# A change to a kernel

A Trainium2 kernel in raw Bass. Each change is traced through the code before it is run; then its result is given, and at the end why.

## The inputs

From the reference program:

~~~python
D_MODEL = 1024
BATCH = 1
SEQ = 128
DEPTH = 2
DEC_BATCH = 1
DEC_SEQ = 512
PAST_LEN = 128
GRID_W = 64
N_MIXERS = 2
N_DA = (DEPTH + 1) // 2
N_MLA = DEPTH // 2
DA_HEADS = 8
DA_HEAD_DIM = 64
DA_V_DIM = 2 * DA_HEAD_DIM
MLA_HEADS = 16
MLA_Q_LORA = 512
MLA_KV_LORA = 256
MLA_NOPE = 64
MLA_ROPE = 32
MLA_QK_DIM = MLA_NOPE + MLA_ROPE
MLA_V_DIM = 64
PEER_HEADS = 8
PEER_N_KEYS = 128
PEER_N_EXPERTS = PEER_N_KEYS * PEER_N_KEYS
PEER_KEY_DIM = 256
PEER_HALF = PEER_KEY_DIM // 2
PEER_TOPK = 16
Q_BLOCK = 128
TOK_BLOCK = 128
ROPE_BASE = 10000.0
EPS = 1e-6
kernel_name = "hybrid_diffattn_mla_peer_prefix_dit_step"
~~~

The reference program's inputs, by name, type and shape:

~~~text
x_prompt: float32 [1, 128, 1024]
x_sample: float32 [1, 512, 1024]
cache_da_k: float32 [1, 1, 128, 16, 64]
cache_da_v: float32 [1, 1, 128, 8, 128]
cache_mla_ckv: float32 [1, 1, 128, 256]
cache_mla_kpe: float32 [1, 1, 128, 32]
c: float32 [1, 1024]
c_ctx: float32 [1024]
norm1: float32 [2, 1024]
norm2: float32 [2, 1024]
ada_w: float32 [2, 1024, 6144]
ada_b: float32 [2, 6144]
da_wq: float32 [1, 1024, 1024]
da_wk: float32 [1, 1024, 1024]
da_wv: float32 [1, 1024, 1024]
da_wo: float32 [1, 1024, 1024]
da_q_norm: float32 [1, 64]
da_k_norm: float32 [1, 64]
da_lq1: float32 [1, 64]
da_lk1: float32 [1, 64]
da_lq2: float32 [1, 64]
da_lk2: float32 [1, 64]
da_subln: float32 [1, 128]
mla_wdq: float32 [1, 1024, 512]
mla_qa_norm: float32 [1, 512]
mla_wuq: float32 [1, 512, 1536]
mla_wdkv: float32 [1, 1024, 288]
mla_kv_norm: float32 [1, 256]
mla_wukv: float32 [1, 256, 2048]
mla_q_norm: float32 [1, 96]
mla_k_norm: float32 [1, 96]
mla_wo: float32 [1, 1024, 1024]
peer_wq: float32 [2, 1024, 2048]
peer_keys: float32 [2, 8, 2, 128, 128]
peer_u: float32 [2, 16384, 1024]
peer_v: float32 [2, 16384, 1024]
~~~

## The kernel

This version passes the check below. Parts that the changes do not touch are left out, as marked.

~~~python
from contextlib import ExitStack
import numpy as np
import concourse.bass as bass
from concourse import mybir
F32 = mybir.dt.float32
F32R = mybir.dt.float32r
U32 = mybir.dt.uint32
ALU = mybir.AluOpType
ACT = mybir.ActivationFunctionType
AX = mybir.AxisListType.X
P = 128
D = 1024
DC = D // P
TS, TP, TC = 512, 128, 128
T = TS + TP
TK = T + TC
SEG = ((0, 0, TS), (1, TS, T))
EPS = 1e-6
HDA, DDA, VDA = 8, 64, 128
HM, DN, DR, DV = 16, 64, 32, 64
DQ = DN + DR
GH = HM // 2
# ... lines 23 to 28 left out
TB = T // P
BT = 32
TD = 3 * P
GB = (3, 4)
# ... lines 33 to 43 stand in the diff
    def sem(name):
        if name not in sems:
            sems[name] = es.enter_context(nc.semaphore(name))
        return sems[name]
    def sb(stack, name, shape, dt=F32):
        return stack.enter_context(nc.sbuf_tensor(name, shape, dt))
    xT = sb(es, "xT", [P, DC, T])
    hT = sb(es, "hT", [P, DC, T])
    mod = sb(es, "mod", [P, 2, 48, 2])
    ada_b = sb(es, "ada_b", [P, 2, 48])
    c_in = sb(es, "c_in", [P, DC, 2])
    c_silu = sb(es, "c_silu", [P, DC, 2])
    norms = sb(es, "norms", [P, 4, DC])
    gains = sb(es, "gains", [P, 16])
# ... lines 58 to 64 left out
    ring = sb(es, "ring", [P, SLOTS, 4096])
    ps = es.enter_context(nc.psum_tensor("ps", [P, 8, 512], F32))
    ones, ident, rot_da, rot_mla, place = (consts[:, k, :] for k in range(5))
    def bank2(b, n=T, p=P):
        return ps[0:p, b:b + 2, :].rearrange("p a n -> p (a n)")[:, 0:n]
# ... lines 70 to 73 left out
    def chunk_in(e, j):
        e.wait_ge(sem(f"chunk_in{j % SLOTS}"), 16 * (j // SLOTS + 1))
    def load_chunk(sp, ring, j, read):
# ... lines 77 to 154 stand in the diff
            @block.scalar
            def _(act):
                for k in range(DC):
                    act.activation(sq[:, k, :], xT[:, k, :], ACT.Square).then_inc(sem(n + "sq"), 1)
                act.wait_ge(sem(n + "mm"), 1)
                act.activation(sq[:, 0, :], bank2(0), ACT.Sqrt, bias=eps[:], scale=1.0 / D).then_inc(sem(n + "sd"), 1)
                for k in range(DC):
                    for c, a, b in SEG:
                        act.wait_ge(sem(n + "v"), 1 + 2 * k + c + 1)
                        act.activation(hT[:, k, a:b], hT[:, k, a:b], ACT.Identity,
                                       bias=mod[:, l, 24 * half + k, c:c + 1])
            @block.tensor
            def _(pe):
                for k in range(DC):
                    pe.wait_ge(sem(n + "sq"), k + 1)
                    mm = product(pe, bank2(0), ones, sq[:, k, :], k == 0, k == DC - 1)
                mm.then_inc(sem(n + "mm"), 1)
            @block.vector
            def _(v):
                v.wait_ge(sem(n + "sd"), 1)
                v.reciprocal(sq[:, 1, :], sq[:, 0, :]).then_inc(sem(n + "v"), 1)
                v.wait_ge(sem(n + "v"), 1)
                for k in range(DC):
                    for c, a, b in SEG:
# ... lines 179 to 186 stand in the diff
                sp.dma_start(cos[:], inp["cos_da"]).then_inc(sem("da_in"), 16)
# ... lines 188 to 199 stand in the diff
                sp.dma_start(outs["da_v"], V[:, 4, :]).then_inc(sem("stored"), 16)
# ... lines 201 to 213 stand in the diff
                        pe.wait_ge(sem("qk_a"), 2 * (i - 1))
                    w = ring[:, j % SLOTS, :].rearrange("p (c n) -> p c n", c=DC)
                    for dc in range(DC):
                        mm = product(pe, bank2(2 * (i % 2)), w[:, dc, (i % 4) * P:(i % 4 + 1) * P], hT[:, dc, :],
                                     dc == 0, dc == DC - 1)
# ... lines 219 to 234 stand in the diff
                    mm.then_inc(sem("v_mm"), 1)
                pe.wait_ge(sem("v_copied"), 10)
                pe.wait_ge(sem("rs_v"), 2)
                for i in range(16):
                    which, nb = divmod(i, 8)
# ... lines 240 to 242 left out
                    t = (qT, kT)[which]
# ... lines 244 to 247 left out
            def _(act):
                for i in range(16):
                    which, nb = divmod(i, 8)
                    act.wait_ge(sem("qk_mm"), i + 1)
                    act.activation((qT, kT)[which][:, nb, 0:T], bank2(2 * (i % 2)), ACT.Identity,
                                   scale=gains[:, which:which + 1]).then_inc(sem("qk_a"), 1)
                    if i >= 2:
                        act.wait_ge(sem("sq_mm"), i - 1)
                    act.activation(scr[:, 1 + i % 2, :], bank2(2 * (i % 2)), ACT.Square).then_inc(sem("qk_a"), 1)
                for which in range(2):
                    act.wait_ge(sem("sq_mm"), 8 * (which + 1))
                    act.activation(scr[0:16, 4 + which, :], bank2(4 + 2 * which, T, 16), ACT.Sqrt,
                                   bias=eps[0:16], scale=1.0 / DDA).then_inc(sem("sd_a"), 1)
                for i in range(10):
# ... lines 262 to 269 stand in the diff
                v.wait_ge(sem("da_in"), 64)
                n = 0
                for i in range(16):
                    which, nb = divmod(i, 8)
                    b = 4 * (i % 2)
                    t = (qT, kT)[which][:, nb, 0:T]
                    turned = scr[:, 1 + i % 2, :]
                    v.wait_ge(sem("rot_mm"), i + 1)
                    v.tensor_tensor(turned, bank2(b), sin[:, 0:T], ALU.mult).then_inc(sem("rot_v"), 1)
                    v.tensor_tensor(t, t, cos[:, 0:T], ALU.mult).then_inc(sem("rot_v"), 1)
                    n += 2
                    v.wait_ge(sem("rot_v"), n)
                    v.tensor_tensor(t, t, turned, ALU.add).then_inc(sem("rot_v"), 1)
                    n += 1
                    v.wait_ge(sem("rot_v"), n)
                    v.tensor_tensor(t, t, bank2(b + 2), ALU.mult).then_inc(sem("rot_v"), 1)
                    n += 1
    def diff_attention(qT, kT, V, oT, pr, pT):
# ... lines 288 to 291 left out
        with nc.Block() as block:
# ... lines 293 to 334 left out
            def _(v):
                s = sem("da_w")
                for w, (hd, qb) in enumerate(items):
                    n, k0 = width(qb), 8 * w
                    z = small[:, 16 * (w % 2):16 * (w % 2) + 16]
                    for c in range(2):
                        v.wait_ge(sem("da_s"), 2 * w + c + 1)
                        v.tensor_reduce(z[:, c:c + 1], bank2(2 * c, n), AX, ALU.max).then_inc(s, 1)
                        v.wait_ge(s, k0 + 2 * c + 1)
                        v.tensor_scalar(z[:, 2 + c:3 + c], z[:, c:c + 1], -scale, None, ALU.mult).then_inc(s, 1)
                    v.wait_ge(sem("da_exp"), 2 * w + 2)
                    v.reciprocal(z[:, 6:8], z[:, 4:6]).then_inc(s, 1)
                    v.wait_ge(s, k0 + 5)
                    v.tensor_tensor(z[:, 8:9], z[:, 7:8], lam[:, 4:5], ALU.mult).then_inc(s, 1)
                    p0, p1 = pr[:, w % 2, 0, 0:n], pr[:, w % 2, 1, 0:n]
                    v.tensor_scalar(p0, p0, z[:, 6:7], None, ALU.mult).then_inc(s, 1)
                    v.wait_ge(s, k0 + 7)
                    v.scalar_tensor_tensor(p0, p1, z[:, 8:9], p0, ALU.mult, ALU.add).then_inc(s, 1)
            @block.scalar
            def _(act):
# ... lines 355 to 364 left out
                def copies(w):
# ... lines 366 to 370 left out
                    act.copy(pT[:, w % 2, 0:n], bank2(4, n)).then_inc(sem("da_pT"), 1)
                def results(w):
                    hd, qb = items[w]
                    act.wait_ge(sem("da_pv"), w + 1)
                    act.copy(oT[:, hd, qb * P:(qb + 1) * P], ps[:, 6 + w % 2, 0:P]).then_inc(sem("da_o"), 1)
# ... lines 376 to 385 left out
            def _(act):
                for h in range(HDA):
                    if h >= 2:
                        act.wait_ge(sem("sub_mm"), h - 1)
                    act.activation(scr[:, 1 + h % 2, :], oT[:, h, :], ACT.Square).then_inc(sem("sub_sq"), 1)
                act.wait_ge(sem("sub_mm"), HDA)
                act.activation(scr[0:16, 0, :], bank2(0, T, 16), ACT.Sqrt, bias=eps[0:16], scale=1.0 / VDA)\
                   .then_inc(sem("sub_sd"), 1)
            @block.tensor
            def _(pe):
                for h in range(HDA):
                    pe.wait_ge(sem("sub_sq"), h + 1)
                    product(pe, bank2(0, T, 16), ind[:, 1, h, :], scr[:, 1 + h % 2, :], h == 0, h == HDA - 1)\
                        .then_inc(sem("sub_mm"), 1)
                pe.wait_ge(sem("sub_v"), 1)
                for h in range(HDA):
                    if h >= 3:
                        pe.wait_ge(sem("sub_v"), h - 1)
                    product(pe, bank2(2 + 2 * (h % 3)), indT[:, 1, h, :], scr[0:16, 3, :], True, True)\
                        .then_inc(sem("sub_bc"), 1)
            @block.vector
            def _(v):
                v.wait_ge(sem("sub_sd"), 1)
                v.reciprocal(scr[0:16, 3, :], scr[0:16, 0, :]).then_inc(sem("sub_v"), 1)
                for h in range(HDA):
                    v.wait_ge(sem("sub_bc"), h + 1)
                    v.scalar_tensor_tensor(oT[:, h, :], oT[:, h, :], gains[:, 2:3], bank2(2 + 2 * (h % 3)),
                                           ALU.mult, ALU.mult).then_inc(sem("sub_v"), 1)
    def out_product(l, ring, oT, j0, nxt):
        n = f"wo{l}_"
        with nc.Block() as block:
            @block.sync
            def _(sp):
                read = {j0 + c: (sem(n + "mm"), 4 * (c + 1)) for c in range(2)}
                for j in nxt:
                    load_chunk(sp, ring, j, read)
            @block.tensor
            def _(pe):
                for nb in range(DC):
                    j = j0 + nb // 4
                    if nb % 4 == 0:
                        chunk_in(pe, j)
                    if nb >= 4:
                        pe.wait_ge(sem(n + "v"), 2 * (nb - 3))
                    w = ring[:, j % SLOTS, :].rearrange("p (c n) -> p c n", c=DC)
                    for c in range(DC):
                        mm = product(pe, bank2(2 * (nb % 4)), w[:, c, (nb % 4) * P:(nb % 4 + 1) * P], oT[:, c, :],
                                     c == 0, c == DC - 1)
                    mm.then_inc(sem(n + "mm"), 1)
            @block.vector
            def _(v):
                for nb in range(DC):
                    v.wait_ge(sem(n + "mm"), nb + 1)
                    for c, a, b in SEG:
                        v.scalar_tensor_tensor(xT[:, nb, a:b], bank2(2 * (nb % 4))[:, a:b], mod[:, l, 16 + nb, c:c + 1],
                                               xT[:, nb, a:b], ALU.mult, ALU.add).then_inc(sem(n + "v"), 1)
    def mla_compress(ring, cqT, ckvT, kpeT, cos, sin, scr):
        parts = [("q", nb) for nb in range(4)] + [("kv", nb) for nb in range(3)]
        with nc.Block() as block:
            @block.sync
            def _(sp):
                sp.dma_start(cos[:], inp["cos_mla"]).then_inc(sem("mla_in"), 16)
                sp.dma_start(sin[:], inp["sin_mla"]).then_inc(sem("mla_in"), 16)
                sp.dma_start(ckvT[:, :, T:TK], inp["cache_ckv"]).then_inc(sem("mla_in"), 16)
                sp.dma_start(kpeT[:, T:TK], inp["cache_kpe"]).then_inc(sem("mla_in"), 16)
                read = {J_WDQ: (sem("cmp_mm"), 4), J_WDKV: (sem("cmp_mm"), 7)}
                load_chunk(sp, ring, J_GROUP, read)
                load_chunk(sp, ring, J_GROUP + 1, read)
                load_chunk(sp, ring, J_GROUP + 2, read)
                sp.wait_ge(sem("cmp_v"), 2 + 4 + 2)
                sp.dma_start(outs["ckv"], ckvT[:, :, TS:T]).then_inc(sem("stored"), 16)
                sp.wait_ge(sem("cmp_a"), 2 * 6 + 1)
                sp.dma_start(outs["kpe"], kpeT[:, TS:T]).then_inc(sem("stored"), 16)
                sp.wait_ge(sem("stored"), 64)
                sp.wait_ge(sem("mla_in"), 80)
            @block.tensor
            def _(pe):
                def squares(i):
                    which, nb = parts[i]
# ... lines 465 to 482 left out
            def _(act):
                for i, (which, nb) in enumerate(parts):
                    act.wait_ge(sem("cmp_mm"), i + 1)
                    src = bank2(2 * (i % 2))
                    if i == 6:
                        act.copy(kpeT[:, 0:T], bank2(0, T, DR)).then_inc(sem("cmp_a"), 1)
                        continue
                    dst = cqT[:, nb, :] if which == "q" else ckvT[:, nb, 0:T]
                    g = 3 + nb if which == "q" else 7 + nb
                    act.activation(dst, src, ACT.Identity, scale=gains[:, g:g + 1]).then_inc(sem("cmp_a"), 1)
                    if i >= 2:
                        act.wait_ge(sem("cmp_sq"), i - 1)
                    act.activation(scr[:, 1 + i % 2, :], src, ACT.Square).then_inc(sem("cmp_a"), 1)
                act.wait_ge(sem("cmp_sq"), 6)
                act.activation(scr[:, 0, :], bank2(4), ACT.Sqrt, bias=eps[:], scale=1.0 / QL).then_inc(sem("cmp_sd"), 1)
                act.activation(scr[:, 3, :], bank2(6), ACT.Sqrt, bias=eps[:], scale=1.0 / KL).then_inc(sem("cmp_sd"), 1)
            @block.vector
            def _(v):
                s = sem("cmp_v")
                v.wait_ge(sem("cmp_sd"), 2)
                v.reciprocal(scr[:, 0, :], scr[:, 0, :]).then_inc(s, 1)
                v.reciprocal(scr[:, 3, :], scr[:, 3, :]).then_inc(s, 1)
                v.wait_ge(s, 2)
                for nb in range(2):
                    v.tensor_tensor(ckvT[:, nb, 0:T], ckvT[:, nb, 0:T], scr[:, 3, :], ALU.mult).then_inc(s, 1)
                for nb in range(4):
                    v.tensor_tensor(cqT[:, nb, :], cqT[:, nb, :], scr[:, 0, :], ALU.mult).then_inc(s, 1)
    def mla_heads(g, ring, indT, cqT, ckvT, kpeT, qT, kT, V, cos, sin, scr, xk):
# ... lines 511 to 517 left out
        with nc.Block() as block:
            @block.sync
            def _(sp):
                if g == 0:
                    load_chunk(sp, ring, J_GROUP + 3, {J_GROUP: (sem(n + "mm"), GH)})
                else:
                    load_chunk(sp, ring, J_WO1, {})
                    load_chunk(sp, ring, J_WO1 + 1, {J_GROUP + 2: (sem(n + "mm"), GH)})
# ... lines 526 to 545 left out
                    mm.then_inc(sem(n + "mm"), 1)
# ... lines 547 to 571 left out
                    act.wait_ge(sem(n + "mm"), i + 1)
# ... lines 573 to 586 left out
            def _(v):
# ... lines 588 to 592 left out
                for i, (which, h) in enumerate(items):
# ... lines 594 to 604 left out
                    v.tensor_tensor(t, t, bank2(b + 2, m, DQ), ALU.mult).then_inc(sem(n + "v"), 1)
                    k += 1
    def mla_attention(g, qT, kT, V, oT, pr, pT):
# ... lines 608 to 613 left out
        with nc.Block() as block:
# ... lines 615 to 654 left out
            def _(v):
                s = sem(n_ + "w")
                def maxima(w):
# ... lines 658 to 662 left out
                    v.tensor_scalar(z[:, 2:3], z[:, 0:1], -scale, None, ALU.mult).then_inc(s, 1)
                def weights(w):
# ... lines 665 to 670 left out
                    v.tensor_scalar(p0, p0, z[:, 6:7], None, ALU.mult).then_inc(s, 1)
# ... lines 672 to 677 left out
            def _(act):
# ... lines 679 to 686 left out
                def copies(w):
# ... lines 688 to 692 left out
                    act.copy(pT[:, w % 2, 0:n], bank2(4, n)).then_inc(sem(n_ + "pT"), 1)
# ... lines 694 to 706 left out
    def expert_choice(l, w3, pqT, keysT, selT, rows, gates, sc, s2, cand, c2, vals, idxu, posu, idxf, ranks, posf, fs,
# ... lines 708 to 711 left out
        wide = lambda a: a.unsqueeze(3).to_broadcast([P, HP, 16, 16])
        deep = lambda a: a.unsqueeze(2).to_broadcast([P, HP, 16, 16])
        table = lambda k: steps[:, k, :].unsqueeze(1).unsqueeze(1).to_broadcast([P, HP, 16, 16])
        one1 = w3[:].rearrange("p (b t n) -> p b t n", b=2, t=16)
        one2 = pqT[:].rearrange("p b i n -> p b i n")
# ... lines 717 to 722 stand in the diff
                chunk_in(sp, J_PQ[l])
# ... lines 724 to 729 stand in the diff
                    sp.dma_start(dst, stage[:, r % 2].rearrange("p g t k -> p g (t k)")).then_inc(sem(f"gm_out{r % 2}"), 16)
                for q in range(2):
                    sp.wait_ge(sem(f"gm_out{q}"), 16 * (STEPS // 4))
                sp.wait_ge(sem("x_away"), 16 * (l + 1))
            @block.tensor
            def _(pe):
                def project(tb, c):
                    j, n = J_PQ[l] + c, 4 * tb + c
# ... lines 738 to 747 left out
                def scores(tb, c):
# ... lines 749 to 754 left out
                    for i in range(4 * c, 4 * c + 4):
                        mm = pe.matmul(ps[:, c, (i % 4) * P:(i % 4 + 1) * P], pqT[:, tb % 2, i, :],
                                       keysT[:, i, :], start=True, stop=True)
                    mm.then_inc(sem(n_ + "s"), 1)
                def turn_sel(tb):
                    pe.wait_ge(sem(n_ + "sel"), tb + 1)
                    pe.wait_ge(sem(n_ + "f"), 3 * (tb + 1))
                    if tb:
# ... lines 763 to 770 stand in the diff
                    pe.wait_ge(sem("gm_scaled"), r + 1)
                    if r >= 2:
                        pe.wait_ge(sem("gm_g"), r - 1)
                    for t in range(SUB):
                        mm = pe.matmul(ps[:, b + t // 4, (t % 4) * P:(t % 4 + 1) * P], one1[:, r % 2, t, :],
                                       one2[:, r % 2, t, :], start=True, stop=True)
                    mm.then_inc(sem("gm_mm"), 1)
                for n in range(4 * TB + 1):
                    if n < 4 * TB:
# ... lines 780 to 787 stand in the diff
                    gate_step(r)
            @block.scalar
            def _(act):
                def query(n):
                    tb, c = divmod(n, 4)
                    act.wait_ge(sem(n_ + "qm"), n + 1)
                    act.copy(pqT[:, tb % 2, 4 * c:4 * c + 4, :].rearrange("p c n -> p (c n)"),
                             ps[:, 5 + n % 3, :]).then_inc(sem(n_ + "qa"), 1)
                def score(n):
# ... lines 797 to 800 left out
                    act.copy(sc[:, tb % 2, 4 * c:4 * c + 4, :].rearrange("p c n -> p (c n)"), ps[:, c, :])\
                       .then_inc(sem(n_ + "sc"), 1)
                def exps(tb):
                    act.wait_ge(sem(n_ + "v"), (tb + 1) * AT_SUB)
# ... lines 805 to 811 stand in the diff
                    for t in range(DIRECT, SUB):
                        at = act.activation(one2[:, r % 2, t, :], one2[:, r % 2, t, :], ACT.Identity,
                                            scale=selT[:, 2, r * SUB + t:r * SUB + t + 1])
                    at.then_inc(sem("gm_scaled"), 1)
                def evict_g(r):
# ... lines 817 to 820 left out
                    src = ps[:, b:b + 4, :].rearrange("p b (t n) -> p (b t) n", t=4)\
                        .rearrange("p t (g k) -> p t g k", k=NG)
                    dst = stage[:, q, :, (r % 2) * SUB:(r % 2 + 1) * SUB, :].rearrange("p g t k -> p t g k")
                    act.copy(dst, src).then_inc(sem("gm_g"), 1)
# ... lines 825 to 841 left out
            def _(v):
# ... lines 843 to 846 left out
                def finish(tb):
                    f = sem(n_ + "f")
                    v.wait_ge(sem(n_ + "exp"), tb + 1)
                    v.tensor_reduce(small[:, HP:2 * HP], fs[:, tb], AX, ALU.add).then_inc(f, 1)
# ... lines 851 to 856 left out
                def first_sum(tb):
# ... lines 858 to 861 left out
                    v.tensor_tensor(eq[:, 0], eq[:, 0], deep(ranks[:, q]), ALU.mult).then_inc(d, 1)
                    v.wait_ge(d, k)
                    v.tensor_reduce(dec[:, 0], eq[:, 0], AX, ALU.add).then_inc(d, 1)
# ... lines 865 to 874 left out
                def second_sum(tb):
# ... lines 876 to 879 left out
                    v.tensor_tensor(eq[:, 1], eq[:, 1], deep(idxf[:, q, 1:HC:2, :]), ALU.mult).then_inc(d, 1)
                    v.wait_ge(d, 2 * tb + 2)
                    v.tensor_reduce(sel[:, tb, 1], eq[:, 1], AX, ALU.add).then_inc(sem(n_ + "sel"), 1)
# ... lines 883 to 886 left out
                def choose(tb):
# ... lines 888 to 897 left out
                    for i in range(HC):
                        v.match_replace(s2[:, i, :], vals[:, i, 0:8], sc[:, q, i, :], NEG).then_inc(s, 1)
                    k += HC
                    done(k)
                    for i in range(HC):
                        v.max(vals[:, i, 8:16], s2[:, i, :]).then_inc(s, 1)
# ... lines 904 to 906 left out
                    for i in range(HC):
                        v.max_index(idxu[:, i, 8:16], vals[:, i, 8:16], s2[:, i, :]).then_inc(s, 1)
# ... lines 909 to 918 left out
                    v.tensor_tensor(dec16[:, :, 1:17], idxf[:, q, 0:HC:2, :],
                                    steps[:, 2, :].unsqueeze(1).to_broadcast([P, HP, 16]), ALU.add).then_inc(s, 1)
# ... lines 921 to 951 left out
                def gate_step(r):
                    t0 = r * SUB
                    v.wait_ge(sem(n_ + "selT"), r // 8 + 1)
# ... lines 955 to 957 left out
                    v.tensor_tensor(one2[:, r % 2, DIRECT:], selT[:, 1, t0 + DIRECT:t0 + SUB].unsqueeze(2).to_broadcast([P, n, P]),
                                    iota[:].unsqueeze(1).to_broadcast([P, n, P]), ALU.is_equal).then_inc(sem("gm_eq"), 1)
                    for t in range(DIRECT):
                        v.tensor_scalar(one2[:, r % 2, t, :], iota[:], selT[:, 1, t0 + t:t0 + t + 1],
                                        selT[:, 2, t0 + t:t0 + t + 1], ALU.is_equal, ALU.mult)
                    v.tensor_tensor(one1[:, r % 2], selT[:, 0, t0:t0 + SUB].unsqueeze(2).to_broadcast([P, SUB, P]),
                                    iota[:].unsqueeze(1).to_broadcast([P, SUB, P]), ALU.is_equal)\
                     .then_inc(sem("gm_one"), 1)
                dec16 = dec[:, 4:6].rearrange("p a h k -> p (a h k)")[:, 0:HP * 17].rearrange("p (h k) -> p h k", h=HP)
                v.memset(dec16[:, :, 0:1], 0.0)
# ... lines 968 to 973 stand in the diff
        n_ = "ex_"
        N = P // NE
# ... lines 976 to 979 left out
        free = xT[:].rearrange("p k n -> p (k n)")
# ... lines 981 to 986 left out
        with nc.Block() as block:
            @block.sync
            def _(sp):
                for i in range(N):
# ... lines 991 to 993 left out
                    sp.dma_start(rawu[:, s, :], inp["u"][l, i]).then_inc(sem(n_ + f"u_in{s}"), 16)
# ... lines 995 to 1002 left out
                    sp.dma_start(rawv[:, s, :], inp["v"][l, i]).then_inc(sem(n_ + f"v_in{s}"), 16)
                sp.wait_ge(sem(n_ + "acc"), NI)
                sp.dma_start(xT[:], x_dram).then_inc(sem("x_back"), 16)
            @block.gpsimd
            def _(pool):
                for m in range(NI):
                    b, j = divmod(m, P)
                    if m >= GSLOTS:
                        pool.wait_ge(sem(n_ + "acc"), m - GSLOTS + 1)
                    c = b * P + j
                    pool.indirect_dma_start(out=slots[m % GSLOTS], out_offset=None, in_=inp[f"uv{l}"],
                                            in_offset=bass.IndirectOffsetOnAxis(ap=rows[:, c:c + 1], axis=0))\
                        .then_inc(sem(f"row_in{l}{m % GSLOTS}"), 16)
            @block.tensor
            def _(pe):
# ... lines 1018 to 1055 left out
                for dc in range(DC):
                    if dc >= 4:
                        pe.wait_ge(sem(n_ + "x"), 2 * (dc - 3))
                    out = bank2(2 * (dc % 4))
                    for tb in range(TB):
                        src = (Yd[tb] if tb < 3 else Yb[tb - 3])[:, dc * P:(dc + 1) * P]
# ... lines 1062 to 1064 left out
            def _(act):
                def round_u(i, k):
# ... lines 1067 to 1070 left out
                    act.copy(Us[0][:, k, :], rawu[:, i % 2, k * D:(k + 1) * D]).then_inc(sem(n_ + "uh"), 1)
                def round_v(i, k):
# ... lines 1073 to 1076 left out
                    act.copy(Vs[0][:, k, :], rawv[:, i % 2, k * D:(k + 1) * D]).then_inc(sem(n_ + "vh"), 1)
# ... lines 1078 to 1082 left out
                def round_w(i, k):
# ... lines 1084 to 1086 left out
                    act.copy(Ws[i % 2][0][:, k, :], Wf[:, k, :]).then_inc(sem(n_ + "wh"), 1)
# ... lines 1088 to 1097 left out
                act.copy(hs[0][:], hT[:, :, 0:TD]).then_inc(sem(n_ + "hh"), 1)
                for b in range(2):
                    act.wait_ge(sem(n_ + "ht"), b + 1)
                    act.copy(ht[:, b, :], ps[:, 2 * b:2 * b + 2, :].rearrange("p a n -> p (a n)")).then_inc(sem(n_ + "htc"), 1)
# ... lines 1102 to 1117 left out
                for tb in range(3):
                    act.copy(Yd[tb], ps[:, 2 * tb:2 * tb + 2, :].rearrange("p a n -> p (a n)")).then_inc(sem(n_ + "yc"), 1)
            @block.vector
            def _(v):
# ... lines 1122 to 1147 left out
                def accs(n):
# ... lines 1149 to 1153 left out
                    for m in (2 * n, 2 * n + 1):
                        y, x, w = Yg[m % 2], slots[m % GSLOTS][:, D:2 * D], act4[:, n % 2, 2 + m % 2:3 + m % 2]
                        if m % P < 2:
                            v.tensor_scalar(y, x, w, None, ALU.mult).then_inc(sem(n_ + "acc"), 1)
                        else:
                            v.wait_ge(sem(n_ + "acc"), m - 1)
                            v.scalar_tensor_tensor(y, x, w, y, ALU.mult, ALU.add).then_inc(sem(n_ + "acc"), 1)
                    if (2 * n + 2) % P == 0:
                        v.wait_ge(sem(n_ + "acc"), 2 * n + 2)
                        b = 2 * n // P
                        v.tensor_tensor(Yb[b], Yg[0], Yg[1], ALU.add).then_inc(sem(n_ + "ysum"), 1)
# ... lines 1165 to 1182 left out
                for dc in range(DC):
                    v.wait_ge(sem(n_ + "yt"), dc + 1)
                    for c, a, b in SEG:
                        v.scalar_tensor_tensor(xT[:, dc, a:b], bank2(2 * (dc % 4))[:, a:b], mod[:, l, 40 + dc, c:c + 1],
                                               xT[:, dc, a:b], ALU.mult, ALU.add).then_inc(sem(n_ + "x"), 1)
    def expert_layer(l):
        with ExitStack() as st:
            rows, gates = sb(st, f"rows{l}", [P, 2 * P], U32), sb(st, f"gates{l}", [P, 2 * P])
            with ExitStack() as s2:
                norm(l, 1, sb(s2, f"sq{l}", [P, DC, T]))
            with ExitStack() as s2:
                expert_choice(l, sb(s2, f"w3{l}", [P, 4096]), sb(s2, f"pqT{l}", [P, 2, HC, P]), sb(s2, f"keysT{l}", [P, HC, NK]),
# ... lines 1195 to 1201 left out
                              sb(s2, f"decu{l}", [P, 3, HP, 16], U32), sb(s2, f"low{l}", [P, 2, HP, 16]))
            def pair(name, shape):
                return [sb(st, f"{name}{l}{part}", shape, F32R) for part in "hl"]
            experts(l, rows, gates, pair("h", [P, DC, TD]), sb(st, f"ht{l}", [P, 2, D]), pair("U", [P, NE, D]),
                    pair("V", [P, NE, D]), ring[:, 2, 0:2 * TD * NG].rearrange("p (s t k) -> p s t k", s=2, t=TD),
                    ring[:, 0, :].rearrange("p (s n) -> p s n", s=2), ring[:, 1, :].rearrange("p (s n) -> p s n", s=2),
                    [pair("W0", [P, NE, TD]), pair("W1", [P, NE, TD])], sb(st, f"gbuf{l}", [P, GSLOTS - 2, 2 * D]),
                    sb(st, f"act4{l}", [P, 2, 4]))
    with es:
# ... lines 1211 to 1224 stand in the diff
            out_product(0, ring, hT, J_WO0, range(J_PQ[0], J_PQ[0] + 3))
        expert_layer(0)
        with ExitStack() as st:
            indT = sb(st, "indT_mla", [16, 2, 8, P])
            with nc.Block() as block:
                @block.sync
                def _(sp):
                    for name in sorted(sems):
                        if name.startswith(("ch_", "gm_", "ex_")):
                            sp.sem_clear(sems[name])
                    sp.dma_start(indT[:], inp["indT"]).then_inc(sem("mla_in"), 16)
                    for j in range(J_WDQ, J_WDQ + 2):
                        load_chunk(sp, ring, j, {})
# ... lines 1238 to 1242 left out
            cos, sin = sb(st, "cos_mla", [P, TK]), sb(st, "sin_mla", [P, TK])
            with ExitStack() as s2:
                mla_compress(ring, cqT, ckvT, kpeT, cos, sin, sb(s2, "scr_c", [P, 4, T]))
            qT, kT = sb(st, "qTm", [P, GH, T]), sb(st, "kTm", [P, GH, TK])
            V = sb(st, "Vm", [P, 6, GH * DV])
# ... lines 1248 to 1255 left out
        with nc.Block() as block:
            @block.sync
            def _(sp):
                sp.dma_start(outs["y"], xT[:]).then_inc(sem("stored"), 16)
                sp.wait_ge(sem("stored"), 80)
LAM_INIT = 0.8 - 0.6 * float(np.exp(-0.3 * 0))
OUTS = {"y": (P, DC, T), "da_k": (P, HDA, TP), "da_v": (TP, HDA * VDA), "ckv": (P, 2, TP), "kpe": (DR, TP)}
def rope_tables():
# ... lines 1264 to 1267 left out
    for rows, width, first, d in ((64, T, 0, 64), (DQ, TK, DN, DR)):
        cos, sin = np.ones((rows, width), f), np.zeros((rows, width), f)
# ... lines 1270 to 1279 left out
def turn(first, d, n=P):
# ... lines 1281 to 1289 left out
def chunked(w, cols=512):
    K, N = w.shape
    a = np.asarray(w).reshape(K // P, P, N // cols, cols).transpose(2, 1, 0, 3).reshape(N // cols, P, (K // P) * cols)
    return np.pad(a, ((0, 0), (0, 0), (0, 4096 - a.shape[2])))
def kernel(**inputs):
    import concourse.bacc as bacc
    from concourse.bass_utils import run_bass_kernel_spmd
    a = {k: np.asarray(v) for k, v in inputs.items()}
# ... lines 1298 to 1304 stand in the diff
    for g in range(2):
        q = a["mla_wuq"][0][:, g * GH * DQ:(g + 1) * GH * DQ]
# ... lines 1307 to 1310 left out
        wts += [chunked(np.pad(q, ((0, 0), (0, 1024 - GH * DQ))), 1024),
                np.pad(kv, ((0, 0), (0, 4096 - kv.shape[1])))[None]]
    wts += [chunked(a["mla_wo"][0]), chunked(a["peer_wq"][1])]
    gains = np.zeros((P, 16), f)
    gains[:, 0], gains[:, 1] = np.tile(a["da_q_norm"][0], 2), np.tile(a["da_k_norm"][0], 2)
# ... lines 1316 to 1322 left out
    indT = np.zeros((16, 2, 8, P), f)
# ... lines 1324 to 1330 left out
    first = np.array([0, 16, 24, 32, 40, 44, 48, 52] + list(range(56, 64)))
    rd = turn(0, 32) + turn(32, 32)
    both = np.zeros((P, P), f)
# ... lines 1334 to 1337 left out
    sent = {
# ... lines 1339 to 1356 left out
        "u": a["peer_u"].reshape(2, NK, NK // NE, NE, DC, P).transpose(0, 2, 5, 3, 4, 1).reshape(2, NK // NE, P, NE * DC * P),
        "v": a["peer_v"].reshape(2, NK, NK // NE, NE * D).transpose(0, 2, 1, 3),
# ... lines 1359 to 1364 stand in the diff
    arrays = {"in_" + k: np.ascontiguousarray(v) for k, v in sent.items()}
    inp = {k: nc.dram_tensor("in_" + k, arrays["in_" + k].shape, F32, kind="ExternalInput").ap() for k in sent}
    outs = {k: nc.dram_tensor("out_" + k, s, F32, kind="ExternalOutput").ap() for k, s in OUTS.items()}
    g_dram = nc.dram_tensor("gates", (GROUPS, P, TD, NG), F32, kind="Internal").ap()
    x_dram = nc.dram_tensor("x_away", (P, DC, T), F32, kind="Internal").ap()
    mixed(nc, None, inp, outs, g_dram, x_dram)
# ... lines 1371 to 1377 left out
~~~

## The check

Each version is built for the chip and then run in the instruction-level simulator with its race detector on. The run must end, and the outputs must be finite and agree with the reference within bounds. A version can fail by a data race, a semaphore race, a deadlock, NaN or inf, wrong values, a read of memory that it has not written, or a refusal by the build. The simulator fills memory that was never written with NaN and refuses most reads of bytes that still belong to an earlier tile.

## Change 1, to the kernel above

~~~diff
--- before.py
+++ after.py
@@ -33,11 +33,11 @@
 GSLOTS = 6
 NEG = -3.0e38
 SLOTS = 3
-J_ADA = (0, 12)
-J_WQ, J_WK, J_WV, J_WO0 = 24, 26, 28, 30
-J_PQ = (32, 44)
-J_WDQ, J_WDKV, J_GROUP, J_WO1 = 36, 37, 38, 42
-N_CHUNKS = 48
+N_FIRST, N_MID, N_LATE = 4, 16, 24
+J_WQ, J_WK, J_WV, J_WO0 = 4, 6, 8, 10
+J_PQ = (12, 24)
+J_WDQ, J_WDKV, J_GROUP, J_WO1 = 16, 17, 18, 22
+N_CHUNKS = 28
 def mixed(nc, cst, inp, outs, g_dram, x_dram):
     es = ExitStack()
     sems = {}
@@ -77,78 +77,66 @@
         if j - SLOTS in read:
             sp.wait_ge(*read[j - SLOTS])
         sp.dma_start(ring[:, j % SLOTS, :], inp["wts"][j]).then_inc(sem(f"chunk_in{j % SLOTS}"), 16)
-    def modulation(ring, rows, lam_in, indT):
+    def mod_column(pe, out, w, nb):
+        for dc in range(DC):
+            mm = pe.matmul(out, w[:, dc, nb * P:(nb + 1) * P], c_silu[:, dc, :], start=dc == 0, stop=dc == DC - 1)
+        return mm
+    def add_bias(v, l, k0, k1, src):
+        return v.tensor_tensor(mod[:, l, k0:k1, :], src.rearrange("p (k c) -> p k c", c=2),
+                               ada_b[:, l, k0:k1].unsqueeze(2).to_broadcast([P, k1 - k0, 2]), ALU.add)
+    def scale_norm(v, l, half):
+        m = mod[:, l, 24 * half + 8:24 * half + 16, :]
+        return v.scalar_tensor_tensor(m, m, 1.0, norms[:, 2 * half + l, :].unsqueeze(2).to_broadcast([P, DC, 2]),
+                                      ALU.add, ALU.mult)
+    def modulation(ring, lam_in, indT):
         with nc.Block() as block:
             @block.sync
             def _(sp):
-                for name, t in (("c_in", c_in), ("norms", norms), ("gains", gains), ("lam_in", lam_in),
+                sp.dma_start(c_in[:], inp["c_in"]).then_inc(sem("c_in"), 16)
+                for j in range(SLOTS):
+                    sp.dma_start(ring[:, j, :], inp["wts"][j]).then_inc(sem(f"chunk_in{j}"), 16)
+                for name, t in (("norms", norms), ("gains", gains), ("lam_in", lam_in),
                                 ("consts", consts), ("ada_b", ada_b), ("ind", ind), ("iota", iota),
                                 ("steps", steps), ("xT", xT)):
                     sp.dma_start(t[:], inp[name]).then_inc(sem("inputs_in"), 16)
                 sp.dma_start(indT[:], inp["indT"]).then_inc(sem("inputs_in"), 16)
-                for j in range(SLOTS):
-                    sp.dma_start(ring[:, j, :], inp["wts"][j]).then_inc(sem(f"chunk_in{j}"), 16)
-                with sp.Fori(1, 24 // SLOTS) as i:
-                    for s in range(SLOTS):
-                        sp.wait_ge(sem("ada_mm"), i * SLOTS + (s - SLOTS + 1))
-                        src = inp["wts"][bass.ds(i * SLOTS + s, 1)].rearrange("a p n -> p (a n)")
-                        sp.dma_start(ring[:, s, :], src).then_inc(sem(f"chunk_in{s}"), 16)
+                for j in range(SLOTS, N_FIRST):
+                    load_chunk(sp, ring, j, {j - SLOTS: (sem("ada_mm"), j - SLOTS + 1)})
             @block.tensor
             def _(pe):
-                def chunks(i, first=False):
-                    for s in range(SLOTS):
-                        pe.wait_ge(sem(f"chunk_in{s}"), (i + 1) * 16)
-                        if not first:
-                            pe.wait_ge(sem("ada_row"), i * SLOTS + (s + 1 - SLOTS))
-                        w = ring[:, s, :].rearrange("p (c n) -> p c n", c=DC)
-                        for dc in range(DC):
-                            mm = pe.matmul(ps[0:2, s, :], c_silu[:, dc, :], w[:, dc, :], start=dc == 0, stop=dc == DC - 1)
-                        mm.then_inc(sem("ada_mm"), 1)
                 pe.wait_ge(sem("silu"), 1)
-                chunks(0, True)
-                with pe.Fori(1, 24 // SLOTS) as i:
-                    chunks(i)
-                pe.wait_ge(sem("ada_row"), 24)
-                for b in range(96):
-                    mm = pe.transpose(ps[:, 4, 2 * b:2 * b + 2], rows[:, b * P:(b + 1) * P], ident[0:2, 0:2])
-                mm.then_inc(sem("mod_t"), 1)
+                for j in range(N_FIRST):
+                    chunk_in(pe, j)
+                    w = ring[:, j % SLOTS, :].rearrange("p (c n) -> p c n", c=DC)
+                    for nb in range(4):
+                        mm = mod_column(pe, ps[:, 4, (4 * j + nb) * 2:(4 * j + nb) * 2 + 2], w, nb)
+                    mm.then_inc(sem("ada_mm"), 1)
             @block.scalar
             def _(act):
-                act.wait_ge(sem("inputs_in"), 176)
+                act.wait_ge(sem("c_in"), 16)
                 act.activation(c_silu[:], c_in[:], ACT.Silu).then_inc(sem("silu"), 1)
                 act.wait_ge(sem("mod_v"), 4)
                 act.activation(lam[:, 0:2], lam[:, 0:2], ACT.Exp).then_inc(sem("silu"), 1)
-                with act.Fori(0, 24 // SLOTS) as i:
-                    for s in range(SLOTS):
-                        act.wait_ge(sem("ada_mm"), i * SLOTS + (s + 1))
-                        act.copy(rows[:, bass.ds((i * SLOTS + s) * 512, 512)], ps[0:2, s, :])\
-                           .then_inc(sem("ada_row"), 1)
             @block.vector
             def _(v):
                 v.memset(eps[:], EPS)
                 s = sem("mod_v")
-                v.wait_ge(sem("inputs_in"), 176)
+                v.wait_ge(sem("inputs_in"), 160)
                 v.tensor_tensor(lam_in[:, 0, :], lam_in[:, 0, :], lam_in[:, 1, :], ALU.mult).then_inc(s, 1)
                 v.tensor_tensor(lam_in[:, 2, :], lam_in[:, 2, :], lam_in[:, 3, :], ALU.mult).then_inc(s, 1)
                 v.wait_ge(s, 2)
                 v.tensor_reduce(lam[:, 0:1], lam_in[:, 0, :], AX, ALU.add).then_inc(s, 1)
                 v.tensor_reduce(lam[:, 1:2], lam_in[:, 2, :], AX, ALU.add).then_inc(s, 1)
+                v.wait_ge(s, 4)
                 v.wait_ge(sem("silu"), 2)
                 v.tensor_tensor(lam[:, 2:3], lam[:, 1:2], lam[:, 0:1], ALU.subtract).then_inc(s, 1)
                 v.wait_ge(s, 5)
                 v.tensor_scalar(lam[:, 4:5], lam[:, 2:3], -LAM_INIT, None, ALU.add).then_inc(s, 1)
                 v.tensor_scalar(gains[:, 2:3], gains[:, 2:3], 1.0 - LAM_INIT, None, ALU.mult).then_inc(s, 1)
-                v.wait_ge(sem("mod_t"), 1)
-                v.tensor_tensor(mod[:].rearrange("p l k c -> p (l k) c"),
-                                ps[:, 4, 0:192].rearrange("p (k c) -> p k c", c=2),
-                                ada_b[:].rearrange("p l k -> p (l k)").unsqueeze(2).to_broadcast([P, 96, 2]),
-                                ALU.add).then_inc(s, 1)
+                v.wait_ge(sem("ada_mm"), N_FIRST)
+                add_bias(v, 0, 0, 4 * N_FIRST, ps[:, 4, 0:8 * N_FIRST]).then_inc(s, 1)
                 v.wait_ge(s, 8)
-                for l in range(2):
-                    for half in range(2):
-                        m = mod[:, l, 24 * half + 8:24 * half + 16, :]
-                        g = norms[:, 2 * half + l, :].unsqueeze(2).to_broadcast([P, DC, 2])
-                        v.scalar_tensor_tensor(m, m, 1.0, g, ALU.add, ALU.mult).then_inc(s, 1)
+                scale_norm(v, 0, 0).then_inc(s, 1)
     def norm(l, half, sq):
         n = f"norm{l}{half}_"
         with nc.Block() as block:
@@ -179,8 +167,9 @@
                         v.scalar_tensor_tensor(hT[:, k, a:b], xT[:, k, a:b],
                                                mod[:, l, 24 * half + 8 + k, c:c + 1], sq[:, 1, a:b],
                                                ALU.mult, ALU.mult).then_inc(sem(n + "v"), 1)
-    def diff_qkv(ring, indT, qT, kT, V, cos, sin, scr):
+    def diff_qkv(ring, indT, qT, kT, V, cos, sin, scr, abuf):
         rs = scr[:, 0, :]
+        acc = [scr[:, k, 0:512].rearrange("p (c n) -> p c n", c=2) for k in (0, 3)]
         with nc.Block() as block:
             @block.sync
             def _(sp):
@@ -188,12 +177,12 @@
                 sp.dma_start(sin[:], inp["sin_da"]).then_inc(sem("da_in"), 16)
                 sp.dma_start(V[:, 5, :], inp["cache_v"]).then_inc(sem("da_in"), 16)
                 sp.dma_start(kT[:, :, T:TK], inp["cache_k"]).then_inc(sem("da_in"), 16)
-                read = {24 + c: (sem("qk_mm"), 4 * (c + 1)) for c in range(4)}
-                read |= {28 + c: (sem("v_mm"), 5 * (c + 1)) for c in range(2)}
-                for j in range(24, 30):
+                read = {J_WQ + c: (sem("qk_mm"), 4 * (c + 1)) for c in range(4)}
+                read |= {J_WV + c: (sem("v_mm"), 5 * (c + 1)) for c in range(2)}
+                for j in range(J_WQ, J_WV + 2):
                     load_chunk(sp, ring, j, read)
                 for c in range(2):
-                    load_chunk(sp, ring, 30 + c, read)
+                    load_chunk(sp, ring, J_WO0 + c, read)
                 sp.wait_ge(sem("rot_v"), 4 * 16)
                 sp.dma_start(outs["da_k"], kT[:, :, TS:T]).then_inc(sem("stored"), 16)
                 sp.wait_ge(sem("v_copied"), 10)
@@ -201,13 +190,21 @@
                 sp.wait_ge(sem("stored"), 32)
             @block.tensor
             def _(pe):
+                def column_sums(m, bank):
+                    pe.wait_ge(sem("ad_acc"), 2 * DC * (m + 1))
+                    for nb in range(2):
+                        for c in range(2):
+                            at = 256 + 8 * (m // 4) + 4 * (m % 2) + 2 * nb + c
+                            mm = pe.matmul(ps[:, bank, at:at + 1], acc[m % 2][:, c, nb * P:(nb + 1) * P], ones[:, 0:1],
+                                           start=True, stop=True)
+                    mm.then_inc(sem("ad_sum"), 1)
                 def squares(i):
                     which, nb = divmod(i, 8)
                     pe.wait_ge(sem("qk_a"), 2 * (i + 1))
                     product(pe, bank2(4 + 2 * which, T, 16), ind[:, 0, nb, :], scr[:, 1 + i % 2, :],
                             nb == 0, nb == 7).then_inc(sem("sq_mm"), 1)
                 for i in range(16):
-                    j = 24 + i // 4
+                    j = J_WQ + i // 4
                     if i % 4 == 0:
                         chunk_in(pe, j)
                     if i >= 2:
@@ -219,16 +216,20 @@
                     mm.then_inc(sem("qk_mm"), 1)
                     if i >= 1:
                         squares(i - 1)
+                    if 1 <= i <= N_MID // 2:
+                        for m in (2 * i - 2, 2 * i - 1):
+                            column_sums(m, 1 + 2 * ((i + 1) % 2))
                 squares(15)
+                pe.wait_ge(sem("mod_v"), 11)
                 for i in range(10):
                     c, tb = divmod(i, 5)
                     if tb == 0:
-                        chunk_in(pe, 28 + c)
+                        chunk_in(pe, J_WV + c)
                     if i < 4:
                         pe.wait_ge(sem("qk_a"), 32)
                     else:
                         pe.wait_ge(sem("v_copied"), i - 3)
-                    w = ring[:, (28 + c) % SLOTS, :].rearrange("p (c n) -> p c n", c=DC)
+                    w = ring[:, (J_WV + c) % SLOTS, :].rearrange("p (c n) -> p c n", c=DC)
                     for dc in range(DC):
                         mm = pe.matmul(ps[:, i % 4, :], hT[:, dc, tb * P:(tb + 1) * P], w[:, dc, :],
                                        start=dc == 0, stop=dc == DC - 1)
@@ -262,8 +263,39 @@
                     c, tb = divmod(i, 5)
                     act.wait_ge(sem("v_mm"), i + 1)
                     act.copy(V[:, tb, c * 512:(c + 1) * 512], ps[:, i % 4, :]).then_inc(sem("v_copied"), 1)
+            @block.gpsimd
+            def _(pool):
+                for m in range(N_MID):
+                    if m >= 2:
+                        pool.wait_ge(sem("ad_acc"), 2 * DC * (m - 1))
+                    pool.dma_start(abuf[:, m % 2, :], inp["ada_mid"][m]).then_inc(sem(f"ada_in{m % 2}"), 16)
             @block.vector
             def _(v):
+                s = sem("ad_acc")
+                for m in range(N_MID):
+                    w = abuf[:, m % 2, :].rearrange("p (c n) -> p c n", c=DC)
+                    v.wait_ge(sem(f"ada_in{m % 2}"), 16 * (m // 2 + 1))
+                    if m >= 2:
+                        v.wait_ge(sem("ad_sum"), m - 1)
+                    for dc in range(DC):
+                        for c in range(2):
+                            a, by = acc[m % 2][:, c, :], c_silu[:, dc, c:c + 1]
+                            if dc == 0:
+                                v.tensor_scalar(a, w[:, dc, :], by, None, ALU.mult).then_inc(s, 1)
+                            else:
+                                v.wait_ge(s, 2 * DC * m + 2 * (dc - 1) + c + 1)
+                                v.scalar_tensor_tensor(a, w[:, dc, :], by, a, ALU.mult, ALU.add).then_inc(s, 1)
+                v.wait_ge(sem("ad_sum"), N_MID)
+                v.wait_ge(sem("qk_mm"), 16)
+                v.wait_ge(sem("qk_a"), 32)
+                odd = lambda a: a.rearrange("p (a b k) c -> p b a k c", b=2, k=4)
+                for b in range(2):
+                    v.tensor_tensor(odd(mod[:, 0, 4 * N_FIRST:48, :])[:, b],
+                                    ps[:, 1 + 2 * b, 256:256 + 2 * N_MID].rearrange("p (a k c) -> p a k c", k=4, c=2),
+                                    odd(ada_b[:, 0, 4 * N_FIRST:48].unsqueeze(2).to_broadcast([P, 32, 2]))[:, b],
+                                    ALU.add).then_inc(sem("mod_v"), 1)
+                v.wait_ge(sem("mod_v"), 11)
+                scale_norm(v, 0, 1).then_inc(sem("mod_v"), 1)
                 for which in range(2):
                     v.wait_ge(sem("sd_a"), which + 1)
                     v.reciprocal(scr[0:16, 3 * which, :], scr[0:16, 4 + which, :]).then_inc(sem("rs_v"), 1)
@@ -717,6 +749,8 @@
         stage = ring[:, 0:2, :].rearrange("p b (g t k) -> p b g t k", g=GROUPS, t=BT)
         SUB, DIRECT = 16, 6
         STEPS = TD // SUB
+        late = N_LATE if l == 0 else 0
+        halves = xT[:].rearrange("p k n -> p (k n)")[:, 0:4096].rearrange("p (s c n) -> p s c n", s=2, c=DC)
         with nc.Block() as block:
             @block.sync
             def _(sp):
@@ -724,6 +758,13 @@
                 sp.dma_start(w3[:], inp["wts"][J_PQ[l] + 3]).then_inc(sem(f"chunk_in{J_PQ[l] % SLOTS}"), 16)
                 sp.dma_start(keysT[:], inp["keysT"][l]).then_inc(sem("keys_in"), 16)
                 sp.dma_start(x_dram, xT[:]).then_inc(sem("x_away"), 16)
+                if late:
+                    sp.wait_ge(sem("x_away"), 16)
+                for h in range(late):
+                    if h >= 2:
+                        sp.wait_ge(sem("late_mm"), h - 1)
+                    sp.dma_start(halves[:, h % 2].rearrange("p c n -> p (c n)"), inp["ada_late"][h])\
+                        .then_inc(sem(f"late_in{h % 2}"), 16)
                 for r in range(STEPS // 2):
                     sp.wait_ge(sem("gm_g"), 2 * (r + 1))
                     dst = g_dram[:, :, r * BT:(r + 1) * BT, :].rearrange("g p t k -> p g (t k)")
@@ -763,8 +804,14 @@
                         pe.wait_ge(sem(n_ + "selT"), tb)
                     for k in range(3):
                         src = (sel[:, tb, 0], sel[:, tb, 1], fs[:, tb])[k].rearrange("p h k -> p (h k)")
-                        mm = pe.transpose(ps[:, 4, k * P:(k + 1) * P], src, ident)
+                        mm = pe.transpose(ps[:, 5, k * P:(k + 1) * P], src, ident)
                     mm.then_inc(sem(n_ + "t"), 1)
+                def late_half(h):
+                    pe.wait_ge(sem(f"late_in{h % 2}"), 16 * (h // 2 + 1))
+                    for nb in range(2):
+                        at = 384 + (2 * h + nb) * 2
+                        mm = mod_column(pe, ps[:, 4, at:at + 2], halves[:, h % 2], nb)
+                    mm.then_inc(sem("late_mm"), 1)
                 def gate_step(r):
                     b = 4 * (r % 2)
                     pe.wait_ge(sem("gm_one"), r + 1)
@@ -780,8 +827,14 @@
                         project(n // 4, n % 4)
                     if n:
                         scores((n - 1) // 4, (n - 1) % 4)
+                    if n >= 4 and late:
+                        late_half(n - 4)
+                for h in range(4 * TB - 3, late):
+                    late_half(h)
                 for tb in range(3):
                     turn_sel(tb)
+                if late:
+                    pe.wait_ge(sem("mod_v"), 13)
                 pe.wait_ge(sem(n_ + "sc"), 4 * TB)
                 pe.wait_ge(sem(n_ + "selT"), 3)
                 for r in range(STEPS):
@@ -805,7 +858,7 @@
                     act.activation(fs[:, tb], fs[:, tb], ACT.Exp).then_inc(sem(n_ + "exp"), 1)
                 def evict_sel(tb):
                     act.wait_ge(sem(n_ + "t"), tb + 1)
-                    act.copy(selT[:, :, tb * P:(tb + 1) * P], ps[:, 4, 0:3 * P].rearrange("p (k t) -> p k t", k=3))\
+                    act.copy(selT[:, :, tb * P:(tb + 1) * P], ps[:, 5, 0:3 * P].rearrange("p (k t) -> p k t", k=3))\
                        .then_inc(sem(n_ + "selT"), 1)
                 def scaled(r):
                     act.wait_ge(sem("gm_eq"), r + 1)
@@ -968,6 +1021,12 @@
                 for tb in range(TB):
                     choose(tb)
                 finish(TB - 1)
+                if late:
+                    v.wait_ge(sem("late_mm"), late)
+                    add_bias(v, 1, 0, 48, ps[:, 4, 384:480]).then_inc(sem("mod_v"), 1)
+                    v.wait_ge(sem("mod_v"), 13)
+                    for half in range(2):
+                        scale_norm(v, 1, half).then_inc(sem("mod_v"), 1)
                 for r in range(STEPS):
                     gate_step(r)
     def experts(l, rows, gates, hs, ht, Us, Vs, Gt, rawu, rawv, Ws, gbuf, act4):
@@ -1211,14 +1270,14 @@
         with ExitStack() as st:
             indT = sb(st, "indT_da", [16, 2, 8, P])
             with ExitStack() as s2:
-                modulation(ring, sb(s2, "rows", [2, 24 * 512]), sb(s2, "lam_in", [P, 4, DDA]), indT)
+                modulation(ring, sb(s2, "lam_in", [P, 4, DDA]), indT)
             kT = sb(st, "kT", [P, HDA, TK])
             norm(0, 0, kT[:, :, 0:T])
             qT = sb(st, "qT", [P, HDA, T])
             V = sb(st, "V", [P, 6, HDA * VDA])
             with ExitStack() as s2:
                 cos, sin = sb(s2, "cos_da", [P, T]), sb(s2, "sin_da", [P, T])
-                diff_qkv(ring, indT, qT, kT, V, cos, sin, sb(s2, "scr_da", [P, 6, T]))
+                diff_qkv(ring, indT, qT, kT, V, cos, sin, sb(s2, "scr_da", [P, 6, T]), sb(s2, "abuf", [P, 2, 2048]))
             with ExitStack() as s2:
                 diff_attention(qT, kT, V, hT, sb(s2, "pr_da", [P, 2, 2, T]), sb(s2, "pT_da", [P, 2, T]))
             diff_subnorm(indT, hT, kT[:, 0:4, 0:T])
@@ -1298,7 +1357,7 @@
     f = np.float32
     def cols(v):
         return v.reshape(-1, P).T
-    wts = [chunked(a["ada_w"][l]) for l in range(2)]
+    wts = [chunked(a["ada_w"][0])[:N_FIRST]]
     wts += [chunked(a[k][0]) for k in ("da_wq", "da_wk", "da_wv", "da_wo")]
     wts += [chunked(a["peer_wq"][0]), chunked(a["mla_wdq"][0])]
     wts += [chunked(np.pad(a["mla_wdkv"][0], ((0, 0), (0, 512 - KL - DR))))]
@@ -1359,6 +1418,8 @@
         "uv0": np.concatenate([a["peer_u"][0], a["peer_v"][0]], 1),
         "uv1": np.concatenate([a["peer_u"][1], a["peer_v"][1]], 1),
         "wts": np.concatenate(wts, 0),
+        "ada_mid": chunked(a["ada_w"][0], 256)[2 * N_FIRST:, :, :DC * 256],
+        "ada_late": chunked(a["ada_w"][1], 256)[:, :, :DC * 256],
     }
     assert sent["wts"].shape[0] == N_CHUNKS
     nc = bacc.Bacc("TRN2", target_bir_lowering=False, num_devices=1)
~~~

### Trace

1. The hunks in order:
   - Constants: N_FIRST=4, N_MID=16, N_LATE=24; all J_ indices renumbered; 28 chunks.
   - `modulation`: 4 chunks, matmuls into bank 4 columns 0:32, semaphores `c_in`, `ada_mm`, `mod_v`; `rows`, `ada_row` and `mod_t` removed.
   - `diff_qkv`: `abuf`, `acc` on scr rows 0 and 3, gpsimd loads, DVE sums, `column_sums` into banks 1 and 3 columns 256:288, and `ad_acc`, `ad_sum`, `ada_in0/1`.
   - `expert_choice`: late halves staged in xT, bank 4 columns 384:480, `turn_sel` moved to bank 5, `late_in0/1`, `late_mm`.
   - Host: `wts`, `ada_mid`, `ada_late`.

2. Chunk order. Do the indices match `wts`? Ada 0–3, wq 4–5, wk 6–7, wv 8–9, wo 10–11, peer_wq[0] (2048 columns) 12–15, wdq 16, wdkv 17, groups 18–21, wo 22–23, peer_wq[1] 24–27. Total 28, as the assert demands.

3. Ring reuse and counts. `chunk_in` waits for 16*(j//3+1).
   - Chunk 3 reuses slot 0 after `ada_mm` 1.
   - Chunks 4–6 reuse slots whose readers finished in the earlier block. Chunks 7–11 find j-3 in `read` (chunk 10 waits `qk_mm` 16, chunk 11 `v_mm` 5).
   - `out_product` loads 12 (chunk 9 was consumed in `diff_qkv`), then 13 and 14 behind 10 and 11.
   - Chunk 15 goes to w3 and increments `chunk_in0`, since 12%3 = 15%3 = 0; its count is 6, and 15//3+1 = 6.
   - Chunks 16 and 17 take slots 1 and 2 at count 6, and 18 takes slot 0 at 7. Chunks 19–23 follow the same keys, and 24–26 find 21, 22 and 23 consumed.
   - The clear takes "ch_", and `chunk_in` does not start so. The numbering is consistent.

4. `modulation`.
   - `inputs_in` has nine loop loads plus indT, 160, the value `v` waits for. `c_in` has its own semaphore, which act waits for before Silu.
   - PE waits `silu` 1, then chunks 0..3; column (4j+nb)*2 ends at 30:32, and `add_bias` reads 0:32 after `ada_mm` 4.
   - Each column's group finishes before the next start, so the bank-wide bit clear described under PSUM in the Trainium skill destroys no open sum.
   - `mod_v`: 2 products, 2 reductions (4), subtract 5, two scalars 7, bias 8, `scale_norm` 9. act's wait for 4 and `v`'s wait for `silu` 2 do not cross.

5. Mid loads and sums.
   - `chunked(ada_w[0],256)` has 24 pieces of 2048 used columns; `[8:]` leaves 16, starting at column 2048, mod index 16.
   - The pool refills abuf[m%2] after `ad_acc` 16(m-1), which is the end of m-2. Only one load per `ada_in` semaphore is in flight, because DVE waited for the former before finishing it.
   - DVE dc=1, c=0, m=0 waits 1; m=15, dc=7, c=1 waits 240+12+2=254, exactly its predecessor on that accumulator.
   - At m=2, DVE waits `ad_sum` 1, so acc[0] has been read by PE. `column_sums(15)` waits 256, all of it. The pointer scalar c_silu was written in the first block.

6. Do the column sums meet another user of banks 1 and 3? `bank2` takes 640 columns: one whole bank and 128 columns of the next. Columns 256:288 of banks 1 and 3 are thus outside the products.
   - At i=1, product 1 is in banks 2–3, and `squares(0)` has waited `qk_a` 2, so ACT finished both reads of banks 0–1. The sums go to bank 1.
   - At i=2 they go to bank 3 after `qk_a` 4, while ACT reads banks 0–1. At i=8, m=14,15 go to bank 3.
   - Later starts in those banks clear bits, not data, and nothing accumulates onto the sums.
   - DVE reads after `ad_sum` 16, `qk_mm` 16 and `qk_a` 32. PE's V products hold at `pe.wait_ge(sem("mod_v"), 11)`, and `squares(15)` is in banks 6–7. No bank is shared at once.

7. Layout of the sums. With m=4a+2b+e the mod index is 16+8a+4b+2e+nb and the column is 256+8a+2(2e+nb)+c in bank 1+2b. The `odd` view (a b k) with k=2e+nb reads the same place. Shapes are [P,4,4,2] on all operands, with one PSUM input. `mod_v` becomes 10, 11, and `scale_norm(0,1)` makes 12.

8. Does scr clash? Squares use rows 1–2, sd rows 4–5. The reciprocals into rows 0 and 3 come in DVE order after `ad_sum` 16, so PE has read acc. Can the waits cycle? DVE's sums need only the pool and PE's sums; PE's products and ACT's loop need nothing from DVE's later part; `mod_v` 11 needs `squares(14)` at most for ACT, which PE issues earlier. They do not.

9. Late staging. xT is 5120 floats per partition and `halves` uses 4096. SP waits `x_away` 16 before overwriting. The experts block reloads xT from x_dram. Argument lines 1195–1201 are left out; the printed end-of-block `x_away` wait is consistent with no earlier use of xT there. Half h waits `late_mm` h-1, so its slot is free. PE runs h=0..16 for n=4..20, then 17..23: all 24 once. SP's gate stores come after these loads, and the loads depend on PE only before `turn_sel`, so no cycle forms.

10. Bank 4 and bank 5. Late columns end at 384+94+2=480. DVE reads them after `late_mm` 24; PE's gate steps, which use bank 4 at r=1, wait `mod_v` 13, a value reached only by that read since the count was 12.
    Projection also uses bank 5 (n=0,3,…,18). Could `turn_sel(0)` overwrite before the evict of 18? Scores(4,2) need query 18's copy; its wait is in omitted lines 749–753, but pqT cannot be read correctly without it, and ACT completes its copies in order. `turn_sel(1)` waits `selT` 1, and the gate steps wait `selT` 3.

11. Space in `diff_qkv`, in bytes.
    - Globals: xT and hT 40960, ring 49152, mod 768, ada_b 384, small inputs 320, consts 2560, ind 1536, iota 512, steps and others a few hundred: near 96700, partly from omitted declarations.
    - Scope: indT 8192, kT 24576, qT 20480, V 24576, cos and sin 5120, scr 15360, abuf 16384: 114688.
    - Sum near 211400 against about 208 KiB. It appears to fit by about 1,400 bytes, though the unseen declarations keep that from being exact.

12. Weighing: no ordering, count or layout fault emerges. The riskiest access is the column sums held in banks 1 and 3 beside live products, closed by `squares(i - 1)` with its `qk_a` wait and by `pe.wait_ge(sem("mod_v"), 11)`. The residual doubt is the tight SBUF total. The forecast is a pass.

Verdict before the run: it passes the check (chance of passing: 85 in 100).

### Result

The version passed the check. It also gave the right result on a Trainium2 chip.

## Why change 1 passed

A near version failed with a data race:

~~~text
PsumBankConflict: PSUM bank conflict (core 0): DVE READ(ps) and the earlier PE WRITE(ps) both use PSUM bank 4, partitions 0-31, and nothing orders them: the earlier instruction is PE instruction #2409 and engine DVE is only synchronized with PE instructions through #2406.
Prior Instruction I-5131 :  PE Matmult out=[dt.float32@ps_set+2304:[[4096, 128], [1, 128]]] in=[dt.float32@consts_set+128:[[640, 128], [1, 128]], dt.float32@fs0_set+256:[[640, 128], [1, 128]]] start_tensor_calc=True stop_tensor_calc=True is_transpose=True tile_size=(128, 128) tile_position=(0, 0)  update:S[ch_t]++1
[cut]
~~~

From that version to this one:

~~~diff
--- before.py
+++ after.py
@@ -805,5 +805,5 @@
                     for k in range(3):
                         src = (sel[:, tb, 0], sel[:, tb, 1], fs[:, tb])[k].rearrange("p h k -> p (h k)")
-                        mm = pe.transpose(ps[:, 4, k * P:(k + 1) * P], src, ident)
+                        mm = pe.transpose(ps[:, 5, k * P:(k + 1) * P], src, ident)
                     mm.then_inc(sem(n_ + "t"), 1)
                 def late_half(h):
@@ -859,5 +859,5 @@
                 def evict_sel(tb):
                     act.wait_ge(sem(n_ + "t"), tb + 1)
-                    act.copy(selT[:, :, tb * P:(tb + 1) * P], ps[:, 4, 0:3 * P].rearrange("p (k t) -> p k t", k=3))\
+                    act.copy(selT[:, :, tb * P:(tb + 1) * P], ps[:, 5, 0:3 * P].rearrange("p (k t) -> p k t", k=3))\
                        .then_inc(sem(n_ + "selT"), 1)
                 def scaled(r):
~~~

The place where the near version broke is PSUM bank 4 in `expert_choice`. The late modulation products lie there in columns 384:480. DVE reads them in `add_bias(v, 1, 0, 48, ps[:, 4, 384:480])` after `late_mm` 24, while PE goes on to `turn_sel`, which does not wait for that read.

The near version put those transposes in bank 4 too. Its message names PE instruction #2409, a transpose at `ps_set+2304`. 2304 = 4*512 + 256 is bank 4, k=2, and it increments `ch_t`. DVE was ordered with PE only through #2406. The DVE read is not printed in full; it is likely `add_bias`. The columns are disjoint (0:384 against 384:480), but the message counts by bank and partitions, and the Trainium skill's PSUM page says the same: a TensorE write and a VectorE read of one bank and quadrant at once collide even at disjoint columns.

The wait `pe.wait_ge(sem("mod_v"), 13)` stands after the `turn_sel` loop, so it could not order the transposes there. With `turn_sel` and `evict_sel` in bank 5, PE's next write to bank 4 is the gate step r=1, behind that wait. `mod_v` stands at 12 before, so only the completed `add_bias` brings 13. The near version was not run on a chip in what is shown.

The trace in hindsight. The forecast was right. Step 10 decided it: bank 4 is read after `late_mm` 24, PE returns to it at r=1 behind `mod_v` 13, and the transposes are in bank 5. Step 12 ranks the column sums in banks 1 and 3 as the riskiest access, while the near run broke at bank 4. Step 10 rested on left-out lines for the copy of query 18 before bank 5 is reused, and steps 9 and 11 on left-out arguments and declarations. The result settles for the simulator that these orders hold, and the build settles that the space, about 211400 of about 212800 bytes, suffices.

To carry over. When new PSUM results are parked in unused columns of a bank, list every later access to that whole bank by another engine. Check that each of them is ordered before the read by the reader's own waits or stands behind the guarding wait, since disjoint columns do not separate engines.
